# A change to a kernel

A Trainium2 kernel in raw Bass. Each change is traced through the code before it is run; then its result is given, and at the end why.

## The inputs

From the reference program:

~~~python
D_MODEL = 1024
BATCH = 1
SEQ = 128
DEPTH = 2
DEC_BATCH = 1
DEC_SEQ = 512
PAST_LEN = 128
GRID_W = 64
N_EVEN = (DEPTH + 1) // 2
N_ODD = DEPTH // 2
NORM_EPS = 1e-6
GDN_HEADS = 4
GDN_DK = 128
GDN_DV = 128
GDN_CONV_W = 5
GDN_CHUNK = 64
HY_CH = 512
HY_ORDER = 2
HY_CONV_W = 3
HY_EMB = 33
HY_BANDS = (HY_EMB - 1) // 2
HY_FILTER_HIDDEN = 64
HY_DECAY_TARGET = 1e-2
HY_SHORT_DECAY_PCT = 0.3
HY_LONG_DECAY_PCT = 1.5
GQA_HEADS = 4
GQA_KV_HEADS = 2
GQA_HEAD_DIM = 128
MLA_HEADS = 4
MLA_Q_RANK = 256
MLA_KV_RANK = 128
MLA_NOPE_DIM = 128
MLA_ROPE_DIM = 64
MLA_V_DIM = 128
ROPE_THETA = 10000.0
Q_BLOCK = 128
GDN_QK_W = GDN_HEADS * GDN_DK
GDN_W = GDN_HEADS * GDN_DV
EVEN_SPLITS = (GDN_QK_W, GDN_QK_W, GDN_W, 2 * GDN_HEADS, 2 * GDN_HEADS, GDN_W, HY_CH, HY_CH, HY_CH, HY_CH)
EVEN_IN = sum(EVEN_SPLITS)
EVEN_MIX = GDN_W + HY_CH
GQA_W = GQA_HEADS * GQA_HEAD_DIM
GQA_KV_W = GQA_KV_HEADS * GQA_HEAD_DIM
MLA_W = MLA_HEADS * MLA_V_DIM
ODD_IN = sum(ODD_SPLITS)
~~~

The reference program's inputs, by name, type and shape:

~~~text
x_prompt: float32 [1, 128, 1024]
x_sample: float32 [1, 512, 1024]
state_gdn_fwd: float32 [1, 1, 4, 128, 128]
state_gdn_bwd: float32 [1, 1, 4, 128, 128]
cache_gqa_k: float32 [1, 1, 128, 2, 128]
cache_gqa_v: float32 [1, 1, 128, 2, 128]
cache_mla_ckv: float32 [1, 1, 128, 128]
cache_mla_kpe: float32 [1, 1, 128, 64]
c: float32 [1, 1024]
c_ctx: float32 [1024]
mod_w: float32 [2, 1024, 3072]
mod_b: float32 [2, 3072]
pre_norm_g: float32 [2, 1024]
post_norm_g: float32 [2, 1024]
even_in_w: float32 [1, 1024, 4112]
gdn_conv_w: float32 [1, 5, 1536]
gdn_a_log: float32 [1, 2, 4]
gdn_dt_bias: float32 [1, 2, 4]
gdn_norm_g: float32 [1, 128]
hyena_conv_w: float32 [1, 3, 1536]
hyena_conv_b: float32 [1, 1536]
hyena_ffn_w1: float32 [1, 33, 64]
hyena_ffn_b1: float32 [1, 64]
hyena_ffn_w2: float32 [1, 64, 64]
hyena_ffn_b2: float32 [1, 64]
hyena_ffn_w3: float32 [1, 64, 2048]
hyena_sin_freq: float32 [1, 2, 64]
hyena_bias: float32 [1, 2, 512]
even_out_w: float32 [1, 1024, 1024]
odd_in_w: float32 [1, 1024, 2496]
gqa_q_norm_g: float32 [1, 128]
gqa_k_norm_g: float32 [1, 128]
mla_q_norm_g: float32 [1, 256]
mla_q_up: float32 [1, 256, 768]
mla_kv_norm_g: float32 [1, 128]
mla_kv_up: float32 [1, 128, 1024]
odd_out_w: float32 [1, 1024, 1024]
~~~

## The kernel

This version passes the check below. Parts that the changes do not touch are left out, as marked.

~~~python
import math
from contextlib import ExitStack
import numpy as np
import concourse.bass as bass
from concourse import mybir
F32 = mybir.dt.float32
I32 = mybir.dt.int32
ALU = mybir.AluOpType
ACT = mybir.ActivationFunctionType
AXX = mybir.AxisListType.X
P = 128
D = 1024
KD = D // P
LS, LP = 512, 128
NT = (LS + LP) // P
TS = LS // P
TP = TS
TOK = LS + LP
H = 4
# ... lines 20 to 24 left out
RQ, RKV, ROPE = 256, 128, 64
WC = 256
WSLOTS = 3
ZPAD = TOK + 8
CMW = TOK + 4
CMP = LS + 4
BASE = 16
LEVELS = [16, 32, 64]
GROUPS = [[0, 1], [2, 3, 4]]
CHAINS = [2 * len(g) for g in GROUPS]
EARLY = [(0, j) for j in range(8)]
LATE = [(1, j) for j in range(8)] + [(0, j) for j in range(8, 12)]
LAST = [(1, j) for j in range(8, 12)]
def row(which):
# ... lines 39 to 54 stand in the diff
         ("sums01", 4), ("in_v1", 3), ("back", 2 * NT), ("keys01", 4), ("sums23", 4), ("in_z1", 3), ("sums4", 2),
         ("tr_v", NT),
# ... lines 57 to 68 left out
UNITS = [("sample", 0), ("sample", 1), ("sample", 2), ("sample", 3), ("prompt", 0),
         ("sample", 4), ("sample", 5), ("sample", 6), ("prompt", 4), ("sample", 7)]
OUT_ORDER = [TP, 0, 1, 2, 3]
def fill_starts(fills):
    start, at = {}, 0
# ... lines 74 to 81 left out
def unit_fills(start):
    at = start["att"]
# ... lines 84 to 96 left out
def inverse_fills(start):
    sums = {0: start["sums01"], 1: start["sums01"] + 2, 2: start["sums23"], 3: start["sums23"] + 2,
            4: start["sums4"]}
    keys = {0: start["keys01"], 1: start["keys01"] + 2, 2: start["keys2"], 3: start["keys3"], 4: start["keys4"]}
# ... lines 101 to 107 left out
def constants():
# ... lines 109 to 123 left out
    half = np.arange(P) + 0.5
# ... lines 125 to 136 left out
        tt = np.linspace(0.0, 1.0, n, dtype=f32)[:, None]
# ... lines 138 to 145 left out
    for width in (128, ROPE):
        r = width // 2
        half = r // 2
# ... lines 149 to 157 left out
def program(nc, a, out, consts):
    start = fill_starts(FILLS)
    ctx = ExitStack()
    with ctx:
        def sb(name, shape, dt=F32):
            return ctx.enter_context(nc.sbuf_tensor(name, shape, dt))
        def sem(name):
            return ctx.enter_context(nc.semaphore(name))
        ps = ctx.enter_context(nc.psum_tensor("ps", [P, BANKS, 512], F32))
        ctx.enter_context(nc.allow_non_contiguous_dma("small parameter vectors"))
        hT = sb("hT", [P, KD, TOK])
        mix = sb("mix", [P, 8, TOK])
        wring = sb("wring", [P, WSLOTS, KD, WC])
        xreg = sb("xreg", [P, 2 * 4 * CMW])
        pad = sb("pad", [P, 2, ZPAD])
# ... lines 173 to 189 left out
        ab = sb("ab", [P, NT, 16])
        ostat = ab[:, :, :].rearrange("p t c -> p (t c)").rearrange("p (a t c) -> p a t c", a=2, t=NT)
        eps = sb("eps", [P, 3])
        phase = sb("phase", [P, 28704])
        def view(at, *shape):
            n = int(np.prod(shape))
            v = phase[:, at:at + n]
            if len(shape) == 1:
                return v
            names = "abcd"[:len(shape)]
            return v.rearrange(f"p ({' '.join(names)}) -> p {' '.join(names)}",
                               **{k: s for k, s in zip(names, shape)})
# ... lines 202 to 219 left out
        abw, ab_parts = view(26120, KD, 32), view(26640, TOK)
        film_w = view(26376, 264)
        h2, turns, turns_f = view(26640, TOK), view(27280, TOK), view(27920, TOK)
# ... lines 223 to 228 stand in the diff
        qT, kT = view(7680, H, TOK), view(10240, H, TOK)
        v_cm = view(23040, 4, CMW)
# ... lines 231 to 258 left out
        rr, vn, S, Sp = dec[0], dec[1], gm0[0], gm0[1]
# ... lines 260 to 262 left out
        diag1 = view(5120, 8, P)
        xn = view(23040, NT, D)
# ... lines 265 to 274 stand in the diff
        wsum = [view(12864 + 1024 * n, 4, WC) for n in range(4)]
        wsum_half = [[view(12864 + 2048 * s + 512 * n, 4, P) for n in range(4)] for s in range(2)]
        first, second, third = [view(27136 + 512 * n, 512) for n in range(3)]
        prob = [view(0, H, 640), view(2560, H, 640)]
        probT = [view(7936, NT, 512), view(10496, NT, 512)]
        GE, BE, CS, EG, NEG, TOT, KDF, GL, T0, T1, T3 = range(11)
        bank_full = [sem(f"bank_full{b}") for b in range(BANKS)]
        bank_free = [sem(f"bank_free{b}") for b in range(BANKS)]
        w_landed = [sem(f"w_landed{s}") for s in range(WSLOTS + 3)]
# ... lines 284 to 301 left out
        odd_in = sem("odd_in")
# ... lines 303 to 318 left out
        rstd_ready = sem("rstd_ready")
# ... lines 320 to 325 stand in the diff
        YQ_ready = sem("YQ_ready")
# ... lines 327 to 352 left out
        wsum_ready = sem("wsum_ready")
        middle_ready = sem("middle_ready")
        oinv_ready = sem("oinv_ready")
        onorm_ready = sem("onorm_ready")
        qpe_ready = sem("qpe_ready")
        cache_out = sem("cache_out")
        wide_zero = sem("wide_zero")
# ... lines 360 to 365 stand in the diff
        spec_f = [[start["spec%d" % (5 * o + j // 2)] + j % 2 for j in range(10)] for o in range(2)]
        row_f = {which: start[row(which)[0]] for which in EARLY + LATE + LAST}
        col_f = {which: start[col(which)[0]] for which in EARLY + LATE + LAST}
        turned_f = [start["hT0"] + n for n in range(2 * NT)], \
# ... lines 370 to 379 left out
        def bank(f):
            return ps[:, f % BANKS, :]
        def wait_full(eng, f):
            eng.wait_ge(bank_full[f % BANKS], f // BANKS + 1)
        def wait_free(eng, f):
            if f >= BANKS:
                eng.wait_ge(bank_free[f % BANKS], f // BANKS)
        def wait_drained(eng, f):
            eng.wait_ge(bank_free[f % BANKS], f // BANKS + 1)
        def full(f):
            return bank_full[f % BANKS]
        def free(f):
            return bank_free[f % BANKS]
        def wchunk(i):
            return wring[:, slot_of[i], :, :] if slot_of[i] < WSLOTS else view((0, 16960, 19008)[slot_of[i] - WSLOTS], KD, WC)
        def wait_chunk(eng, i):
            eng.wait_ge(w_landed[slot_of[i]], 16 * (slot_of[:i].count(slot_of[i]) + 1))
        PAIRS = ((1, 2), (3, 4))
        def token_rows(j):
            return v_all[:, 0:NT, :] if j == 3 else ztm[:, :, j - (j > 3), :]
        def chunk_halves(s):
            if s < 2:
                wa, wb = wchunk(chunk_of[st_f[s][6]]), wchunk(chunk_of[st_f[s][7]])
            else:
# ... lines 404 to 409 stand in the diff
            return slice(t * P, t * P + P) if t < TS else slice(CMP, CMP + P)
        def halves(ap, b):
            return ap.rearrange("p (h n two b) -> p h n two b", h=H, two=2, b=b)
        def chunk_list():
            lst = []
            mod = a["mod_w"]
            even, odd = a["even_in_w"][0], a["odd_in_w"][0]
            def modulation_chunk(which):
                return (mod[which[0]], WC * which[1], WC, row_f[which])
# ... lines 419 to 428 stand in the diff
                lst.append((even, (Q0, K0, V0)[j // 2] + WC * (j % 2), WC, f + 2))
                if j == 1:
                    lst += late
# ... lines 432 to 446 left out
        chunk_of = {}
# ... lines 448 to 450 left out
        slot_of = [i % WSLOTS for i in range(len(EARLY))]
        evens = 0
        for _, _, _, last in chunks[len(EARLY):z1_at - 4]:
# ... lines 454 to 463 left out
        def _(sp):
            w3_in = a["hyena_ffn_w3"][0].rearrange("k (o s c) -> k o s c", o=2, s=2)
            for half in range(2):
                for sign in range(2):
                    sp.dma_start(w3[64 * half:64 * half + 64, :, sign, :], w3_in[:, :, half, :]).then_inc(tap_in, 16)
# ... lines 469 to 471 left out
            def load_chunk(i):
                w, c0, n, last = chunks[i]
# ... lines 474 to 501 left out
        def _(pool):
            steps = [0]
            def chained(ins):
                steps[0] += 1
                ins.then_inc(pool_step, 1)
                pool.wait_ge(pool_step, steps[0])
# ... lines 508 to 606 left out
            pool.dma_start(x[:, TP, :], a["x_prompt"][0]).then_inc(xback_in, 16)
# ... lines 608 to 615 left out
            pool.dma_start(v_all[:, NT, :], a["cache_gqa_v"][0, 0].rearrange("t h d -> t (h d)")).then_inc(odd_in, 16)
            pool.dma_start(rope, consts["k_rope"].rearrange("(t p) n -> p t n", p=P)).then_inc(odd_in, 16)
            for n, nm in enumerate(("gqa_q_norm_g", "gqa_k_norm_g", "mla_kv_norm_g")):
                pool.dma_start(g_rows[:, n, :], a[nm].broadcast_to([P, P])).then_inc(odd_in, 16)
            pool.dma_start(q_up, a["mla_q_up"][0].rearrange("(k p) n -> p k n", p=P)).then_inc(odd_in, 16)
# ... lines 621 to 632 stand in the diff
            pool.dma_start(out["new_gqa_v"][0, 0].rearrange("t h d -> t (h d)"), v_all[:, TP, :]).then_inc(stored, 16)
            pool.dma_start(out["new_mla_ckv"][0, 0], ztm[:, TP, 4, 0:RKV]).then_inc(stored, 16)
            pool.dma_start(out["new_mla_kpe"][0, 0], ztm[:, TP, 4, RKV:RKV + ROPE]).then_inc(stored, 16)
# ... lines 636 to 649 left out
        def _(act):
            steps = [0]
            def chained(ins):
                steps[0] += 1
                ins.then_inc(act_step, 1)
                act.wait_ge(act_step, steps[0])
# ... lines 656 to 667 left out
            act.dma_start(film_w[0:33, 0:128].rearrange("k (r c) -> k r c", r=2),
                          a["hyena_ffn_w1"][0].unsqueeze(1).broadcast_to([33, 2, 64])).then_inc(film_in, 16)
            act.dma_start(pos_rows[0:33, LS:TOK], consts["k_pos_p"]).then_inc(film_in, 16)
            for half in range(2):
                at = slice(64 * half, 64 * half + 64)
                act.dma_start(film_w[at, 256:257], a["hyena_ffn_b1"][0].rearrange("(c o) -> c o", o=1))\
                   .then_inc(film_col, 16)
                act.dma_start(film_w[at, 258:260], a["hyena_sin_freq"][0].rearrange("l c -> c l")).then_inc(film_col, 16)
# ... lines 676 to 694 left out
            def take_modulation_rows(which):
                for group in (EARLY, LATE):
                    if which in group[2:]:
                        wait_full(act, col_f[group[group.index(which) - 2]])
                f = row_f[which]
                wait_full(act, f)
                nc.scalar.activation(rows_at[which], bank(f)[:, 0:WC], ACT.Copy).then_inc(free(f), 1)
# ... lines 702 to 768 left out
            def take_rows(f, n, pair=()):
                if n >= 1:
                    act.wait_ge(conv_ready, 2 * n)
                else:
                    act.wait_ge(pad_zero, 1)
                for m in range(2):
                    wait_full(act, f + m)
                    nc.scalar.activation(pad[:, m, 2:2 + LS], bank(f + m), ACT.Copy).then_inc(free(f + m), 1)
                    if m == 0 and pair:
                        take_modulation_rows(pair[0])
                wait_full(act, f + 2)
                nc.scalar.activation(pad[:, :, LS + 6:LS + 6 + LP],
                                     bank(f + 2)[:, 0:2 * P].rearrange("p (m n) -> p m n", m=2), ACT.Copy)\
                    .then_inc(free(f + 2), 1)
                if pair:
                    take_modulation_rows(pair[1])
            def take_turned(f0, dst):
# ... lines 786 to 793 stand in the diff
                        wait_full(act, f)
                        nc.scalar.activation(ab_parts[:, at], bank(f)[:, 0:at.stop - at.start], ACT.Copy)\
# ... lines 796 to 810 left out
            nc.scalar.activation(gsm[:, BE, :, :], ab[:, :, 8:16], ACT.Exp, scale=-1.0).then_inc(g_act, 1)
# ... lines 812 to 957 left out
            def square_columns(t, ns):
# ... lines 959 to 961 left out
                for n in ns:
                    lo, w = ((n * P, P) if n < 6 else (8 * P, P) if n == 6 else (6 * P, 2 * P))
# ... lines 964 to 966 left out
            def inverse_norms(pieces):
# ... lines 968 to 972 left out
                lo, hi = pieces[0][0], pieces[-1][1]
# ... lines 974 to 1005 left out
            for t in range(NT + 1):
                f = start["tr_att"] + 3 * t
                if t < NT:
# ... lines 1009 to 1012 left out
                    for k in range(2):
                        ins = nc.scalar.activation(mqT[:, k, toks(t)], bank(f)[:, (2 + k) * P:(3 + k) * P], ACT.Copy,
                                                   scale=vec1[:, 97 + k:98 + k])
                    ins.then_inc(free(f), 1)
# ... lines 1017 to 1029 stand in the diff
                    f = start["q_nope"] + h
                    wait_full(act, f)
                    nc.scalar.activation(dst[:, h, 0:LS], bank(f), ACT.Copy).then_inc(free(f), 1)
# ... lines 1033 to 1036 left out
            for t in range(NT):
                f = start["q_pe"] + t
                wait_full(act, f)
                nc.scalar.activation(qpe[:, t, :], bank(f)[:, 0:WC], ACT.Copy).then_inc(free(f), 1)
            for h in range(H):
                f = start["k_nope"] + h
                wait_full(act, f)
                nc.scalar.activation(knT[:, h, 0:LS], bank(f), ACT.Copy).then_inc(free(f), 1)
            for g in range(2):
                f = start["k_nope"] + H + g
                wait_full(act, f)
                nc.scalar.activation(knT[:, 2 * g:2 * g + 2, LS:TOK + P],
                                     bank(f).rearrange("p (h c) -> p h c", h=2), ACT.Copy).then_inc(free(f), 1)
            for t in range(NT + 1):
                f = start["v_up"] + t
                wait_full(act, f)
                nc.scalar.activation(vm[:, t, :], bank(f), ACT.Copy).then_inc(free(f), 1)
# ... lines 1054 to 1060 stand in the diff
                scale = (P if h < 4 else P + ROPE) ** -0.5
                f = units[u]["s"]
# ... lines 1063 to 1066 left out
                for g in range(4):
                    act.wait_ge(max_ready, 4 * u + g + 1)
                    keys = slice(LS, 640) if kind == "sample" else slice(0, P)
# ... lines 1070 to 1077 left out
            def take_probT(u):
                kind, h = UNITS[u]
                for k in range(5 if kind == "sample" else 1):
                    f = units[u]["t"] + k
                    wait_full(act, f)
                    nc.scalar.activation(probT[u % 2][:, k, :], bank(f), ACT.Copy).then_inc(free(f), 1)
# ... lines 1084 to 1100 left out
        def _(pe):
            def mm(o, l, r, first=True, last=True):
                return nc.tensor.matmul(o, l, r, start=first, stop=last)
            idn = ident[:, :]
# ... lines 1105 to 1116 left out
            def gather_modulation(which):
                f = row_f[which]
                wait_free(pe, f)
                pe.wait_ge(scond_ready, 2)
                i = chunk_of[f]
                wait_chunk(pe, i)
                for k in range(KD):
                    q = 32 * (k % 4)
                    ins = nc.tensor.matmul(bank(f)[q:q + 32, 0:WC], scond[:, k, :], wchunk(i)[:, k, :],
                                           start=k < 4, stop=k >= 4, tile_position=(0, q))
                ins.then_inc(full(f), 1)
            def turn_modulation(which):
                f = col_f[which]
                wait_free(pe, f)
                wait_drained(pe, row_f[which])
                for m in range(2):
                    ins = nc.tensor.transpose(bank(f)[:, m * P:m * P + P], rows_at[which][:, m * P:m * P + P], idn)
                ins.then_inc(full(f), 1)
# ... lines 1135 to 1212 left out
            waiting = []
            def project_cm(f, pair=()):
                i = chunk_of[f + 2]
                wait_chunk(pe, i)
                w = wchunk(i)
                for m in range(2):
                    wait_free(pe, f + m)
                    for k in range(KD):
                        ins = mm(bank(f + m), w[:, k, m * P:m * P + P], hT[:, k, 0:LS], k == 0, k == KD - 1)
                    ins.then_inc(full(f + m), 1)
                    if waiting:
                        turn_modulation(waiting.pop())
                    if m == 0 and pair:
                        gather_modulation(pair[0])
                        waiting.append(pair[0])
                if f == hy_rows[0]:
                    for n in range(2):
                        wait_drained(pe, turned_f[0][2 * TP + n])
                wait_free(pe, f + 2)
                for m in range(2):
                    for k in range(KD):
                        ins = mm(bank(f + 2)[:, m * P:m * P + P], w[:, k, m * P:m * P + P], hT[:, k, LS:TOK],
                                 k == 0, k == KD - 1)
                ins.then_inc(full(f + 2), 1)
# ... lines 1237 to 1242 stand in the diff
                    ins = nc.tensor.transpose(bank(f)[:, h * P:h * P + P], src(h), idn)
                ins.then_inc(full(f), 1)
# ... lines 1245 to 1253 left out
            def gather_ab():
                pe.wait_ge(ab_in, 48)
                for n, at in enumerate((slice(0, LS), slice(LS, TOK))):
                    f = start["ab"] + n
                    wait_free(pe, f)
                    for k in range(KD):
                        q = 32 * (k % 4)
                        ins = nc.tensor.matmul(bank(f)[q:q + 32, 0:at.stop - at.start], abw[:, k, :], hT[:, k, at],
                                               start=k < 4, stop=k >= 4, tile_position=(0, q))
                    ins.then_inc(full(f), 1)
            def turn_ab():
                for n, tiles in enumerate((range(TS), (TP,))):
                    f = start["tr_ab"] + n
                    wait_free(pe, f)
                    wait_drained(pe, start["ab"] + n)
# ... lines 1269 to 1281 stand in the diff
                f = start[f"fft{o}"]
                if o == 0:
# ... lines 1284 to 1290 left out
                for s in range(2):
                    wait_free(pe, f)
                    mm(bank(f), dft_p[:, s * P:s * P + P], hy_v[:, TP, :]).then_inc(full(f), 1)
# ... lines 1294 to 1526 left out
            A11, A12, A21, A22 = [hT[:, 4 * k:4 * k + 4, WC * r:WC * r + WC] for r in range(2) for k in range(2)]
# ... lines 1528 to 1537 left out
            def seven_products(s):
                X, W, V, Z, R, V2, X2, Z2 = st_f[s]
                B11, B12, B21, B22 = chunk_halves(s)
                T1, T2, T3, T4 = wsum if s < 2 else wsum_half[s % 2]
                S1, S2, S3, S4 = mixed
# ... lines 1543 to 1584 left out
            for t in range(NT + 1):
                f = start["tr_att"] + 3 * t
                if t < NT:
                    pe.wait_ge(onorm_ready, t + 1)
                    turn4(f, lambda h: ztm[:, t, h // 2, (h % 2) * P:(h % 2) * P + P])
# ... lines 1590 to 1596 stand in the diff
                    wait_free(pe, f)
# ... lines 1598 to 1604 stand in the diff
            for h in range(H):
                f = start["q_nope"] + h
# ... lines 1607 to 1632 left out
            for t in range(NT + 1):
                f = start["v_up"] + t
                wait_free(pe, f)
                mm(bank(f), ckvT[:, toks(t)], kw[:, :, P:2 * P]).then_inc(full(f), 1)
            for t in range(NT):
                f = start["tr_qpe"] + t
                if t < TS:
                    pe.wait_ge(qpe_ready, t + 1)
                else:
# ... lines 1642 to 1669 stand in the diff
                f = units[u]["t"]
                if u == 0:
# ... lines 1672 to 1676 left out
            def values(u):
                kind, h0 = UNITS[u]
# ... lines 1679 to 1684 left out
                if kind == "sample":
                    for k in range(5):
                        ins = mm(bank(f), vals(h0, k if k < TS else NT), probT[u % 2][:, k, :], k == 0, k == 4)
                else:
                    for g in range(4):
# ... lines 1690 to 1696 stand in the diff
                turn_probabilities(u)
                if u + 2 < len(UNITS):
# ... lines 1699 to 1712 left out
        def _(dve):
            steps = [0]
            def chained(ins):
                steps[0] += 1
                ins.then_inc(dve_step, 1)
                dve.wait_ge(dve_step, steps[0])
# ... lines 1719 to 1727 left out
            lo = two_pi - hi
            dve.wait_ge(film_col, 16 * 4)
            ts(film_w[:, 260:262], film_w[:, 258:260], 1.0 / two_pi, None, ALU.mult)
            for layer in range(2):
# ... lines 1732 to 1736 left out
                pieces = [(start[("film", "film2")[layer]] + n, c0, c1) for n, (c0, c1) in enumerate(((0, LS), (LS, TOK)))]
# ... lines 1738 to 1756 left out
            def take_modulation(which):
                layer, j = which
                f = col_f[which]
                to = modc_l[layer][:, 2 * j:2 * j + 2, :]
                wait_full(dve, f)
                nc.vector.tensor_reduce(to, bank(f)[:, 0:2 * P].rearrange("p (m q c) -> p m c q", m=2, q=4)[:, :, 0:2, :],
                                        AXX, ALU.add).then_inc(free(f), 1)
                wait_drained(dve, f)
                tt(to, to, vec1[:, 24 * layer + 2 * j:24 * layer + 2 * j + 2].unsqueeze(2).broadcast_to([P, 2, 2]),
                   ALU.add).then_inc(mod_ready, 1)
                modulated.append(which)
                dve.wait_ge(mod_ready, len(modulated))
# ... lines 1769 to 1783 left out
            def scale_factors(layer):
                stt(acol_l[layer][:, :, :], modc_l[layer][:, 8:16, :], 1.0,
                    vec1[:, 48 + 8 * layer:56 + 8 * layer].unsqueeze(2).broadcast_to([P, KD, 2]),
                    ALU.add, ALU.mult).then_inc(acol_ready, 1)
# ... lines 1788 to 1791 left out
            def split_pairs(pairs):
# ... lines 1793 to 1799 left out
                for (first, second, lo, hi, swap), done in zip(pairs, low):
                    dve.wait_ge(dve_step, done)
# ... lines 1802 to 1824 left out
            nc.vector.memset(pad[:, :, :], 0.0).then_inc(pad_zero, 1)
            def modulate_x(layer, places):
                for n in places:
# ... lines 1828 to 1830 left out
                    for k in range(4, KD):
                        c = 0 if t < TS else 1
                        ins = ts(hT[:, k, toks(t)], bank(f)[:, (k - 4) * P:(k - 4) * P + P],
                                 acol_l[layer][:, k, c:c + 1], modc_l[layer][:, k, c:c + 1], ALU.mult, ALU.add)
                    ins.then_inc(free(f), 1)
# ... lines 1836 to 1842 stand in the diff
                        src = pad[:, m, 2 - width // 2 + j:2 - width // 2 + j + CMW]
# ... lines 1844 to 1848 left out
                        elif j < width - 1:
                            chained(stt(o, src, w, o, ALU.mult, ALU.add))
                        else:
                            stt(o, src, w, o, ALU.mult, ALU.add).then_inc(conv_ready, 1)
# ... lines 1853 to 1864 stand in the diff
                        f = start["tr_ab"] + g
                        wait_full(dve, f)
                        parts = bank(f)[:, 0:tiles * P].rearrange("p (t q c) -> p t c q", t=tiles, q=4)[:, :, 0:16, :]
                        nc.vector.tensor_reduce(ab[:, t:t + tiles, :], parts, AXX, ALU.add).then_inc(free(f), 1)
# ... lines 1869 to 1872 left out
            for o in range(2):
# ... lines 1874 to 1891 left out
                for half in (upper, lower):
# ... lines 1893 to 1902 left out
                    dve.wait_ge(Y_ready, 3 * o + (1 if half is upper else 2))
# ... lines 1904 to 1907 left out
                tt(YP[:, 3, :], U1[:, 0, :], U1[:, 1, :], ALU.subtract).then_inc(Ysum_ready, 1)
# ... lines 1909 to 2010 left out
            def invert_blocks(n):
# ... lines 2012 to 2023 left out
                done = [mark(ins)] * 2
# ... lines 2025 to 2047 left out
            def merge_level(g, l):
                chains, nch = g["chains"], len(g["chains"])
                fl, b = g["levels"][l], LEVELS[l]
                for m, (t, d) in enumerate(chains):
                    wait_full(dve, fl + m)
                    at = 160 + 64 * (len(LEVELS) * d + l)
# ... lines 2054 to 2163 left out
            def sum_chunks(s):
                B11, B12, B21, B22 = chunk_halves(s)
                T1, T2, T3, T4 = wsum if s < 2 else wsum_half[s % 2]
# ... lines 2167 to 2177 left out
            def sum_rows():
                A11, A12, A21, A22 = [hT[:, 4 * k:4 * k + 4, WC * r:WC * r + WC] for r in range(2) for k in range(2)]
                S1, S2, S3, S4 = mixed
# ... lines 2181 to 2199 left out
            def add_middle(s):
                X, W, V, Z, R, V2, X2, Z2 = st_f[s]
# ... lines 2202 to 2205 left out
                wait_drained(dve, V)
                add_products(s, Z, result_block(s, 1, 1), third, False)
                add_products(s, Z, block_of(s, second), second)
            def add_last(s):
                X, W, V, Z, R, V2, X2, Z2 = st_f[s]
                add_products(s, V2, result_block(s, 1, 0), third)
                add_products(s, X2, result_block(s, 0, 0), first)
                wait_drained(dve, Z)
# ... lines 2214 to 2243 left out
            def norm_latent(t):
                z = ztm[:, t, :, :].rearrange("p j c -> p (j c)")
                ins = scale_columns(t, ((8 * P, 1, P, 6, 2), (6 * P, 1, 2 * P, 7, None)))
                if t < TS:
# ... lines 2248 to 2254 stand in the diff
            sum_rows()
            add_middle(0)
# ... lines 2257 to 2264 left out
            dve.wait_ge(odd_in, 160)
# ... lines 2266 to 2289 left out
            for t in range(NT):
                f = start["tr_att"] + 3 * t
                wait_full(dve, f)
                nc.vector.tensor_copy(oq[:, :, toks(t)], heads(bank(f))).then_inc(free(f), 1)
            for t in range(TS):
                wait_drained(dve, start["q_pe"] + t)
                rotate(qpe[:, t, :], 4, ROPE, rope[:, t, 2 * P:2 * P + ROPE],
                       rope[:, t, 2 * P + ROPE:2 * P + 2 * ROPE]).then_inc(qpe_ready, 1)
# ... lines 2298 to 2372 left out
    arrays, ins, outs, tables = {}, {}, {}, {}
# ... lines 2374 to 2376 left out
        ins[name] = nc.dram_tensor(f"in_{name}", v.shape, mybir.dt.from_np(v.dtype), kind="ExternalInput").ap()
# ... lines 2378 to 2385 left out
~~~

## The check

Each version is built for the chip and then run in the instruction-level simulator with its race detector on. The run must end, and the outputs must be finite and agree with the reference within bounds. A version can fail by a data race, a semaphore race, a deadlock, NaN or inf, wrong values, a read of memory that it has not written, or a refusal by the build. The simulator fills memory that was never written with NaN and refuses most reads of bytes that still belong to an earlier tile.

## Change 1, to the kernel above

~~~diff
--- before.py
+++ after.py
@@ -39,16 +39,17 @@
     return ("row%d.%d" % which, 1)
 def col(which):
     return ("col%d.%d" % which, 1)
-def with_two(name, n):
-    return [(name, 3), row(LATE[n]), col(LATE[n]), row(LATE[n + 1]), col(LATE[n + 1])]
+def with_two(name, n, fills=3):
+    return [(name, fills), row(LATE[n]), col(LATE[n]), row(LATE[n + 1]), col(LATE[n + 1])]
+SEVEN = (1, 2, 3, 4)
 SPEC_PAIRS = [("spec%d" % n, 2) for n in range(10)]
 FILLS = [("film", 2), ("vectors", 2), ("film2", 2), ("filt0", 2 * NT), row((0, 0)), ("filt1", 2 * NT),
          col((0, 0)), row((0, 1)), row((0, 2))] \
     + SPEC_PAIRS[0:2] + [col((0, 1)), col((0, 2)), row((0, 3))] + SPEC_PAIRS[2:3] + [col((0, 3)), row((0, 4))] \
     + SPEC_PAIRS[3:5] + [col((0, 4)), row((0, 5))] + SPEC_PAIRS[5:6] + [col((0, 5)), row((0, 6))] \
     + SPEC_PAIRS[6:8] + [col((0, 6)), row((0, 7))] + SPEC_PAIRS[8:9] + [col((0, 7))] + SPEC_PAIRS[9:10] \
-    + [("hT0", 2 * NT)] + with_two("hv0", 0) + [("ab", 2)] + with_two("hv1", 2) + [("tr_ab", 2)] + with_two("hx10", 4) + [("tr_hv", NT)] \
-    + with_two("hx11", 6) + with_two("hx20", 8) \
+    + [("hT0", 2 * NT)] + with_two("hv0", 0) + [("ab", 2)] + with_two("hv1", 2, 7) + [("tr_ab", 2)] + with_two("hx10", 4, 7) + [("tr_hv", NT)] \
+    + with_two("hx11", 6, 7) + with_two("hx20", 8, 7) \
     + [("tr_hx", NT), ("fft0", 10), ("hx21", 3), ("hg0", 3), ("fft0_back", 5), ("fft1", 10), ("hg1", 3),
        ("in_q0", 3), ("fft1_back", 5)] + with_two("in_q1", 10) + [
          ("in_k0", 3), ("cumsum", 1), ("tr_q", NT), ("in_k1", 3), ("in_v0", 3), ("tr_k", NT),
@@ -223,6 +224,10 @@
         rows_at = {which: pflat[:, WC * (n % 2):WC * (n % 2) + WC] for n, which in enumerate(EARLY)}
         rows_at.update({which: mflat[:, (1024, 2304)[n % 2]:(1280, 2560)[n % 2]] for n, which in enumerate(LATE)})
         rows_at.update({which: mflat[:, WC * n:WC * n + WC] for n, which in enumerate(LAST)})
+        HALF = TOK // 2
+        even_mixed = [view(at, 4, HALF) for at in (2816, 9728, 16896, 18944)]
+        even_wsum = [view(23552 + 512 * n, 4, P) for n in range(4)]
+        even_first, even_second, even_third = [view(27400 + HALF * n, HALF) for n in range(3)]
         YP = xreg[:, 0:NT * 512].rearrange("p (t n) -> p t n", t=NT)
         YQ = xreg[:, NT * 512:2 * NT * 512].rearrange("p (t n) -> p t n", t=NT)
         q_tm, k_tm, v_tm = view(0, NT, 512), view(2560, NT, 512), view(5120, NT, 512)
@@ -265,10 +270,11 @@
         ztm, v_all = view(0, NT, 5, WC), view(6400, NT + 1, WC)
         rope, g_rows = view(7936, TS, 384), view(9472, 3, P)
         q_up, kv_up = view(9856, 2, 768), view(11392, 1024)
-        c_k, c_ckv, c_kpe = view(12416, 2 * P), view(12672, P), view(12800, ROPE)
+        c_k, c_ckv, c_kpe = view(12416, 2 * P), view(12672, P), view(12800, 2 * ROPE)
         oq, ok = view(13056, H, TOK), view(15616, 2, TOK + P)
         mqT, ckvT = view(17152, 2, TOK), view(18432, TOK + P)
         qnT, qpT = view(19200, H, TOK), view(21760, H, TOK)
+        qflat = view(24320, NT * WC)
         qpe, knT = view(24320, NT, WC), view(25600, H, TOK + P)
         vm, kpT = hflat[:, 0:3072].rearrange("p (t n) -> p t n", t=NT + 1), hflat[:, 3072:3072 + TOK + P]
         mixed = [view(23040 + 1024 * n, 4, 2 * P) for n in range(4)]
@@ -320,6 +326,9 @@
         xn_ready = sem("xn_ready")
         pad_zero = sem("pad_zero")
         conv_ready = sem("conv_ready")
+        even_mixed_ready = sem("even_mixed_ready")
+        even_wsum_ready = sem("even_wsum_ready")
+        even_middle_ready = sem("even_middle_ready")
         cm_ready = sem("cm_ready")
         Y_ready = sem("Y_ready")
         Ysum_ready = sem("Ysum_ready")
@@ -360,6 +369,7 @@
         max_ready = sem("max_ready")
         prob_ready = sem("prob_ready")
         hy_rows = [start[name] for name in ("hv0", "hv1", "hx10", "hx11", "hx20", "hx21")]
+        hy_last = [f + (6 if n in SEVEN else 2) for n, f in enumerate(hy_rows)]
         hy_gates = [start["hg0"], start["hg1"]]
         tr_hy = [start["tr_hv"], start["tr_hx"]]
         qkv_f = [start[f"in_{c}{j}"] for c in "qkv" for j in range(2)]
@@ -404,6 +414,11 @@
                 w = wchunk(chunk_of[st_f[s][7]])
                 wa, wb = w[:, :, 0:P], w[:, :, P:2 * P]
             return wa[:, 0:4, :], wb[:, 0:4, :], wa[:, 4:8, :], wb[:, 4:8, :]
+        def even_quarters(n):
+            w = wchunk(chunk_of[hy_last[n]])
+            return w[:, 0:4, 0:P], w[:, 0:4, P:2 * P], w[:, 4:8, 0:P], w[:, 4:8, P:2 * P]
+        def rope_rows(t):
+            return slice(ROPE * (t % 2), ROPE * (t % 2) + ROPE)
         def toks(t):
             return slice(t * P, t * P + P)
         def cols(t):
@@ -419,10 +434,9 @@
             lst += [modulation_chunk(which) for which in EARLY]
             late = [modulation_chunk(which) for which in LATE]
             columns = [c0 + WC * half for c0 in (HV0, HX10, HX20) for half in range(2)]
-            for n, f in enumerate(hy_rows):
-                lst.append((even, columns[n], WC, f + 2))
-                if n < 5:
-                    lst += [late.pop(0), late.pop(0)]
+            lst.append((even, columns[0], WC, hy_last[0]))
+            for n in range(5):
+                lst += [late.pop(0), (even, columns[n + 1], WC, hy_last[n + 1]), late.pop(0)]
             for half, f in enumerate(hy_gates):
                 lst.append((even, HG0 + WC * half, WC, f + 2))
             for j, f in enumerate(qkv_f):
@@ -621,12 +635,10 @@
             pool.dma_start(kv_up, a["mla_kv_up"][0]).then_inc(odd_in, 16)
             pool.dma_start(c_k, a["cache_gqa_k"][0, 0].rearrange("t h d -> t (h d)")).then_inc(odd_in, 16)
             pool.dma_start(c_ckv, a["cache_mla_ckv"][0, 0]).then_inc(odd_in, 16)
-            pool.dma_start(c_kpe, a["cache_mla_kpe"][0, 0]).then_inc(odd_in, 16)
+            pool.dma_start(c_kpe.rearrange("p (r c) -> p r c", r=2),
+                           a["cache_mla_kpe"][0, 0].unsqueeze(1).broadcast_to([P, 2, ROPE])).then_inc(odd_in, 16)
             wait_full(pool, st_f[5][7])
-            nc.gpsimd.memset(kpT[ROPE:P, :], 0.0).then_inc(wide_zero, 1)
-            pool.wait_ge(wide_zero, 1)
-            nc.gpsimd.memset(qpT[ROPE:P, :, :], 0.0).then_inc(wide_zero, 1)
-            pool.wait_ge(wide_zero, 2)
+            nc.gpsimd.memset(qpT, 0.0).then_inc(wide_zero, 1)
             pool.wait_ge(onorm_ready, NT)
             wait_drained(pool, in_f[5][NT - 1])
             pool.dma_start(out["new_gqa_k"][0, 0].rearrange("t h d -> t (h d)"), ztm[:, TP, 2, :]).then_inc(stored, 16)
@@ -786,8 +798,19 @@
                 for t in range(NT):
                     wait_full(act, f0 + t)
                     nc.scalar.activation(dst[:, t, :], bank(f0 + t), ACT.Copy).then_inc(free(f0 + t), 1)
+            def copy_even_first(n):
+                f = hy_rows[n]
+                wait_full(act, f)
+                if n > SEVEN[0]:
+                    wait_drained(act, hy_rows[n - 1] + 5)
+                nc.scalar.activation(even_first, bank(f)[:, 0:HALF], ACT.Copy).then_inc(free(f), 1)
             for n in range(5):
-                take_rows(hy_rows[n], n, LATE[2 * n:2 * n + 2])
+                if n in SEVEN:
+                    copy_even_first(n)
+                    take_modulation_rows(LATE[2 * n])
+                    take_modulation_rows(LATE[2 * n + 1])
+                else:
+                    take_rows(hy_rows[n], n, LATE[2 * n:2 * n + 2])
                 if n == 0:
                     for g, at in enumerate((slice(0, LS), slice(LS, TOK))):
                         f = start["ab"] + g
@@ -1017,13 +1040,13 @@
                     f += 1
                     wait_full(act, f)
                     nc.scalar.activation(ckvT[:, toks(t)], bank(f)[:, 0:P], ACT.Copy)
-                    nc.scalar.activation(kpT[0:ROPE, toks(t)], bank(f)[0:ROPE, P:2 * P], ACT.Copy).then_inc(free(f), 1)
+                    nc.scalar.activation(kpT[:, toks(t)], bank(f)[:, P:2 * P], ACT.Copy).then_inc(free(f), 1)
                 else:
                     wait_full(act, f)
                     nc.scalar.activation(ok[:, :, toks(t)], bank(f)[:, 0:2 * P].rearrange("p (h c) -> p h c", h=2),
                                          ACT.Copy)
                     nc.scalar.activation(ckvT[:, toks(t)], bank(f)[:, 2 * P:3 * P], ACT.Copy)
-                    nc.scalar.activation(kpT[0:ROPE, toks(t)], bank(f)[0:ROPE, 3 * P:4 * P], ACT.Copy)\
+                    nc.scalar.activation(kpT[:, toks(t)], bank(f)[:, 3 * P:4 * P], ACT.Copy)\
                         .then_inc(free(f), 1)
             for n, dst in ((0, qnT),):
                 for h in range(H):
@@ -1054,7 +1077,9 @@
             for t in range(NT):
                 f = start["tr_qpe"] + t
                 wait_full(act, f)
-                nc.scalar.activation(qpT[0:ROPE, :, toks(t)], bank(f)[0:ROPE, :].rearrange("p (h c) -> p h c", h=H),
+                half = rope_rows(t)
+                act.wait_ge(wide_zero, 1)
+                nc.scalar.activation(qpT[half, :, toks(t)], bank(f)[half, :].rearrange("p (h c) -> p h c", h=H),
                                      ACT.Copy).then_inc(free(f), 1)
             def exponentials(u):
                 kind, h = UNITS[u]
@@ -1237,6 +1262,32 @@
                 if pair:
                     gather_modulation(pair[1])
                     waiting.append(pair[1])
+            def even_product(f, w, rows_):
+                wait_free(pe, f)
+                for k in range(4):
+                    ins = mm(bank(f)[:, 0:HALF], w[:, k, :], rows_[:, k, :], k == 0, k == 3)
+                ins.then_inc(full(f), 1)
+            def project_seven(n):
+                wait_chunk(pe, chunk_of[hy_last[n]])
+                X, W, V, Z, V2, X2, Z2 = [hy_rows[n] + i for i in range(7)]
+                A11, A12, A21, A22 = [hT[:, 4 * k:4 * k + 4, HALF * r:HALF * r + HALF] for r in range(2) for k in range(2)]
+                B11, B12, B21, B22 = even_quarters(n)
+                T1, T2, T3, T4 = even_wsum
+                S1, S2, S3, S4 = even_mixed
+                even_product(X, B11, A11)
+                turn_modulation(waiting.pop())
+                pe.wait_ge(even_mixed_ready, 4)
+                pe.wait_ge(even_wsum_ready, 4 * (n - SEVEN[0]) + 4)
+                even_product(W, T2, S2)
+                even_product(V, T3, S3)
+                gather_modulation(LATE[2 * n])
+                even_product(Z, T1, S1)
+                even_product(V2, T4, A22)
+                turn_modulation(LATE[2 * n])
+                even_product(X2, B21, A12)
+                even_product(Z2, B22, S4)
+                gather_modulation(LATE[2 * n + 1])
+                waiting.append(LATE[2 * n + 1])
             def turn4(f, src):
                 wait_free(pe, f)
                 for h in range(H):
@@ -1269,13 +1320,14 @@
                     for t in tiles:
                         ins = nc.tensor.transpose(bank(f)[:, t % TS * P:t % TS * P + P], ab_parts[:, toks(t)], idn)
                     ins.then_inc(full(f), 1)
-            for n in range(3):
-                project_cm(hy_rows[n], LATE[2 * n:2 * n + 2])
-                if n < 2:
-                    (gather_ab, turn_ab)[n]()
+            project_cm(hy_rows[0], LATE[0:2])
+            gather_ab()
+            project_seven(1)
+            turn_ab()
+            project_seven(2)
             turn_hyena(0)
-            for n in range(3, 5):
-                project_cm(hy_rows[n], LATE[2 * n:2 * n + 2])
+            project_seven(3)
+            project_seven(4)
             turn_modulation(waiting.pop())
             turn_hyena(1)
             for o in range(2):
@@ -1590,7 +1642,7 @@
                     turn4(f + 1, lambda h: ztm[:, t, 2 + h // 2, (h % 2) * P:(h % 2) * P + P])
                     wait_free(pe, f + 2)
                     nc.tensor.transpose(bank(f + 2)[:, 0:P], ztm[:, t, 4, 0:P], idn)
-                    nc.tensor.transpose(bank(f + 2)[0:ROPE, P:2 * P], ztm[:, t, 4, P:P + ROPE], idn)\
+                    nc.tensor.transpose(bank(f + 2)[:, P:2 * P], ztm[:, t, 4, P:2 * P], idn)\
                         .then_inc(full(f + 2), 1)
                 else:
                     pe.wait_ge(odd_in, 160)
@@ -1598,7 +1650,7 @@
                     for h in range(2):
                         nc.tensor.transpose(bank(f)[:, h * P:h * P + P], c_k[:, h * P:h * P + P], idn)
                     nc.tensor.transpose(bank(f)[:, 2 * P:3 * P], c_ckv, idn)
-                    nc.tensor.transpose(bank(f)[0:ROPE, 3 * P:4 * P], c_kpe, idn).then_inc(full(f), 1)
+                    nc.tensor.transpose(bank(f)[:, 3 * P:4 * P], c_kpe, idn).then_inc(full(f), 1)
             wait_drained(pe, start["tr_att"] + 3 * NT)
             qw = q_up.rearrange("p k (h c) -> p k h c", h=H)
             kw = kv_up.rearrange("p (h c) -> p h c", h=H)
@@ -1642,28 +1694,45 @@
                     wait_drained(pe, start["q_pe"] + t)
                 wait_free(pe, f)
                 for h in range(H):
-                    ins = nc.tensor.transpose(bank(f)[0:ROPE, h * P:h * P + P], qpe[:, t, h * ROPE:(h + 1) * ROPE], idn)
+                    if t % 2:
+                        src = qflat[:, WC * t + (h - 1) * ROPE:WC * t + (h + 1) * ROPE]
+                        ins = nc.tensor.transpose(bank(f)[:, h * P:h * P + P], src, idn)
+                    else:
+                        ins = nc.tensor.transpose(bank(f)[0:ROPE, h * P:h * P + P], qpe[:, t, h * ROPE:(h + 1) * ROPE],
+                                                  idn)
                 ins.then_inc(full(f), 1)
             def scores(u):
                 kind, h0 = UNITS[u]
                 f = units[u]["s"]
-                def product(o, h, q, keys):
+                def rope_product(o, h, t, keys):
+                    half = rope_rows(t)
+                    return nc.tensor.matmul(o, qpT[half, h - 4, toks(t)], kpT[half, keys], start=False, stop=True,
+                                            tile_position=(half.start, 0))
+                def product(o, h, t, keys):
                     if h < 4:
-                        return mm(o, oq[:, h, q], ok[:, h // 2, keys])
-                    mm(o, qnT[:, h - 4, q], knT[:, h - 4, keys], True, False)
-                    return mm(o, qpT[:, h - 4, q], kpT[:, keys], False, True)
+                        return mm(o, oq[:, h, toks(t)], ok[:, h // 2, keys])
+                    mm(o, qnT[:, h - 4, toks(t)], knT[:, h - 4, keys], True, False)
+                    return mm(o, qpT[:, h - 4, toks(t)], kpT[:, keys], False, True)
                 if kind == "sample":
                     wait_free(pe, f)
                     for g in range(4):
-                        ins = product(bank(f)[:, g * P:g * P + P], h0, toks(g), toks(NT))
+                        ins = product(bank(f)[:, g * P:g * P + P], h0, g, toks(NT))
                     ins.then_inc(full(f), 1)
-                    for g in range(4):
-                        wait_free(pe, f + 1 + g)
-                        product(bank(f + 1 + g), h0, toks(g), slice(0, LS)).then_inc(full(f + 1 + g), 1)
+                    if h0 < 4:
+                        for g in range(4):
+                            wait_free(pe, f + 1 + g)
+                            product(bank(f + 1 + g), h0, g, slice(0, LS)).then_inc(full(f + 1 + g), 1)
+                    else:
+                        for pair in ((0, 1), (2, 3)):
+                            for g in pair:
+                                wait_free(pe, f + 1 + g)
+                                mm(bank(f + 1 + g), qnT[:, h0 - 4, toks(g)], knT[:, h0 - 4, 0:LS], True, False)
+                            for g in pair:
+                                rope_product(bank(f + 1 + g), h0, g, slice(0, LS)).then_inc(full(f + 1 + g), 1)
                 else:
                     wait_free(pe, f)
                     for g in range(4):
-                        ins = product(bank(f)[:, g * P:g * P + P], h0 + g, toks(TP), toks(TP))
+                        ins = product(bank(f)[:, g * P:g * P + P], h0 + g, TP, toks(TP))
                     ins.then_inc(full(f), 1)
             def turn_probabilities(u):
                 kind, h0 = UNITS[u]
@@ -1690,7 +1759,6 @@
                         ins = mm(bank(f)[:, g * P:g * P + P], vals(h0 + g, TP), probT[u % 2][:, 0, g * P:g * P + P])
                 ins.then_inc(full(f), 1)
             wait_drained(pe, start["tr_qpe"] + NT - 1)
-            pe.wait_ge(wide_zero, 2)
             scores(0)
             scores(1)
             for u in range(len(UNITS)):
@@ -1836,7 +1904,11 @@
             dve.wait_ge(acol_ready, 1)
             modulate_x(0, range(NT))
             def convolve(f, width, w0, b0, dst, m0):
-                wait_drained(dve, f + 2)
+                if f in [hy_rows[n] for n in SEVEN]:
+                    for last in (f + 4, f + 5, f + 6):
+                        wait_drained(dve, last)
+                else:
+                    wait_drained(dve, f + 2)
                 for m in range(2):
                     o = dst[:, m0 + m, :]
                     for j in range(width):
@@ -1853,12 +1925,69 @@
             def convolve_hyena(n):
                 convolve(hy_rows[n], 3, 60 + 4 * (n // 2), 96 + 4 * (n // 2),
                          (cm[:, 0, :, :], cm[:, 1, :, :], hy_x2)[n // 2], 2 * (n % 2))
+            def sum_even_rows():
+                A11, A12, A21, A22 = [hT[:, 4 * k:4 * k + 4, HALF * r:HALF * r + HALF] for r in range(2) for k in range(2)]
+                S1, S2, S3, S4 = even_mixed
+                for f in turned_f[0]:
+                    wait_drained(dve, f)
+                tt(S1, A21, A22, ALU.add).then_inc(even_mixed_ready, 1)
+                tt(S3, A11, A21, ALU.subtract).then_inc(even_mixed_ready, 1)
+                dve.wait_ge(even_mixed_ready, 1)
+                tt(S2, S1, A11, ALU.subtract).then_inc(even_mixed_ready, 1)
+                dve.wait_ge(even_mixed_ready, 3)
+                tt(S4, A12, S2, ALU.subtract).then_inc(even_mixed_ready, 1)
+            def sum_even_chunk(n):
+                B11, B12, B21, B22 = even_quarters(n)
+                T1, T2, T3, T4 = even_wsum
+                done = 4 * (n - SEVEN[0])
+                if done:
+                    wait_full(dve, hy_rows[n - 1] + 4)
+                wait_chunk(dve, chunk_of[hy_last[n]])
+                tt(T3, B22, B12, ALU.subtract).then_inc(even_wsum_ready, 1)
+                tt(T1, B12, B11, ALU.subtract).then_inc(even_wsum_ready, 1)
+                dve.wait_ge(even_wsum_ready, done + 2)
+                tt(T2, B22, T1, ALU.subtract).then_inc(even_wsum_ready, 1)
+                dve.wait_ge(even_wsum_ready, done + 3)
+                tt(T4, B21, T2, ALU.subtract).then_inc(even_wsum_ready, 1)
+            def add_rows(f, r, m, other, signal):
+                pieces = [(0, 0, HALF)] if r == 0 else [(HALF, 0, LS - HALF), (LS + 4, LS - HALF, LP)]
+                for at, lo, w in pieces:
+                    ins = tt(pad[:, m, 2 + at:2 + at + w], bank(f)[:, lo:lo + w], other[:, lo:lo + w], ALU.add)
+                ins.then_inc(signal, 1)
+            def add_even_middle(n):
+                X, W, V, Z, V2, X2, Z2 = [hy_rows[n] + i for i in range(7)]
+                wait_drained(dve, X)
+                wait_full(dve, W)
+                tt(even_second, bank(W)[:, 0:HALF], even_first, ALU.add).then_inc(free(W), 1)
+                wait_drained(dve, W)
+                wait_full(dve, V)
+                tt(even_third, bank(V)[:, 0:HALF], even_second, ALU.add).then_inc(free(V), 1)
+                wait_drained(dve, V)
+                wait_full(dve, Z)
+                add_rows(Z, 1, 1, even_third, even_middle_ready)
+                tt(even_second, bank(Z)[:, 0:HALF], even_second, ALU.add).then_inc(free(Z), 1)
+                wait_full(dve, V2)
+                add_rows(V2, 1, 0, even_third, free(V2))
+            def add_even_last(n):
+                X, W, V, Z, V2, X2, Z2 = [hy_rows[n] + i for i in range(7)]
+                wait_full(dve, X2)
+                add_rows(X2, 0, 0, even_first, free(X2))
+                wait_drained(dve, Z)
+                wait_full(dve, Z2)
+                add_rows(Z2, 0, 1, even_second, free(Z2))
+            sum_even_rows()
+            take_modulation(LATE[0])
+            sum_even_chunk(1)
             for n in range(5):
-                if n >= 1:
+                if n in SEVEN:
                     take_modulation(LATE[2 * n - 1])
-                if n == 4:
-                    scale_factors(1)
-                take_modulation(LATE[2 * n])
+                    if n == 4:
+                        scale_factors(1)
+                    add_even_middle(n)
+                    if n + 1 in SEVEN:
+                        sum_even_chunk(n + 1)
+                    take_modulation(LATE[2 * n])
+                    add_even_last(n)
                 convolve_hyena(n)
                 if n == 1:
                     for g, (t, tiles) in enumerate(((0, TS), (TP, 1))):
@@ -2248,7 +2377,8 @@
                     chained(ins)
                     ins = rotate(z[:, 9 * P:9 * P + ROPE], 1, ROPE, rope[:, t, 2 * P:2 * P + ROPE],
                                  rope[:, t, 2 * P + ROPE:2 * P + 2 * ROPE])
-                ins.then_inc(onorm_ready, 1)
+                chained(ins)
+                nc.vector.tensor_copy(z[:, 9 * P + ROPE:10 * P], z[:, 9 * P:9 * P + ROPE]).then_inc(onorm_ready, 1)
                 dve.wait_ge(onorm_ready, t + 1)
             sum_chunks(0)
             modulate_x(1, (NT - 1,))
~~~

### Trace

1. Hunks in order.
 - `with_two` takes a fill count; hv1, hx10, hx11 and hx20 take seven PSUM fills instead of three.
 - New views: `even_mixed`, `even_wsum`, `even_first/second/third`.
 - `c_kpe` grows from 64 to 128 columns; `qflat` aliases `qpe`.
 - Three semaphores, `hy_last`, `even_quarters` and `rope_rows` are new, and the chunk list is reordered.
 - Pool: the `c_kpe` DMA is doubled by broadcast, the `kpT` memset goes, and `qpT` is cleared whole with one increment of `wide_zero`.
 - Act: `copy_even_first`, 128-row `kpT` copies, half-row `qpT` copies.
 - PE: `project_seven`, wide transposes, row-tiled rope products, removed `wide_zero` wait.
 - DVE: row sums, chunk sums, product additions, changed `convolve` waits, duplicated kpe columns.

2. Algebra of the seven products. X=A11·B11, W=S2·T2, V=S3·T3, Z=S1·T1, V2=A22·T4, X2=A12·B21, Z2=S4·B22. With T4=B21-T2, `even_second`=X+W and `even_third`=X+W+V. Then Z+third is C22, V2+third is C21, X2+first is C11, and Z2+(Z+second) is C12. The `add_rows` calls write exactly those (r, m) pairs. For r=1, tokens 320..511 land at pad 322..513 and the prompt at 518..645, matching `LS + 6`. The values are right.

3. Can the bank reuse block? Let f be hv1's first fill. Before it stand hv0 at f-9..f-7, row/col L0 at f-6/f-5, row/col L1 at f-4/f-3, and ab at f-2/f-1. Z at f+3 needs col L0 drained, which DVE does before the loop. X2 at f+5 needs col L1, turned right after X and drained at n=1. Row L2 at f+7 needs f-1, drained by Act at n=0. Col L2 at f+8 reuses X's bank after `copy_even_first`.
 A middle trip, hx10: X is f+13 and needs f+5, drained in `add_even_last(1)`; Z2 is f+19 and needs tr_ab at f+11, drained after `convolve(1)`. The last trip, hx20: X is f+40; row L8 at f+47 needs col L7 at f+39, turned after that trip's X and drained at its start. No cycle appears.

4. Does the chunk order starve `sum_even_chunk`? The order is H0, L0, H1, L1, L2, H2, L3, L4, H3. H2 follows L2 in the list, and L1 is gathered at the end of `project_cm(hy_rows[0])`, before DVE needs H2. The slot assignment in lines 454 to 463 is left out, so nothing is claimed about it. The printed order gives no blockage.

5. Are temporaries overwritten early? `even_first` for n=2 waits `hy_rows[1] + 5` drained, its last reader. `even_wsum` for n+1 waits V2 full, the last product reading T4; T1, T2 and T3 were read earlier, and the Trainium skill's TensorE page states that matmuls complete in program order. `even_second` and `even_third` each have a drained wait between write and read. `convolve` waits all of f+4, f+5 and f+6. S2 waits count 1 and S4 waits count 3, so their DVE inputs are complete. `xn` spans 23040..28160 and overlaps `even_wsum`, but it is written only in layer 1, after the last read of `even_wsum`. These close. Other users of the four `even_mixed` regions lie partly in omitted lines.

6. Rope halves. For odd t, `src` spans (h-1)·64 to (h+1)·64, placing head h on rows 64..127. At t=1, h=0 it begins at column 192 of tile 0, inside `qflat` and after tile 0's rotation. `kpT` carries kpe in both halves, for the cache through `c_kpe` and for the tiles through the new `tensor_copy`, which follows a chained wait. The zero half of `qpT` makes the 128-row product right. `act.wait_ge(wide_zero, 1)` precedes the copies, and PE waits for their drain before scores. Row tiles at positions 0 and 64 go to different banks, and 64-row operands start on partitions 0 and 64. The PSUM page's collision case of two row tiles in one bank is avoided. Closed.

7. Does the widened `c_kpe` still fit? Its neighbours are `c_k` at 12416..12672, `c_ckv` at 12672..12800, and `c_kpe`, formerly 12800..12864. Now `view(12800, 2 * ROPE)` covers 12800..12928. The next listed view, `oq`, begins at 13056, but `wsum = [view(12864 + 1024 * n, 4, WC) ...]` begins at 12864. `wsum[0]` is 12864..13888, and `wsum_half[0][0]` also starts at 12864. So columns 12864..12928, 256 bytes on every partition, now belong to both.

8. Does an order keep the two apart? Pool issues `pool.dma_start(c_kpe.rearrange(...), ...)` and only afterwards runs `wait_full(pool, st_f[5][7])`. That is the wait for the final product of the last seven-product group, so the DMA is not held behind the products using the sums. Could the load instead be forced before them? DVE runs `sum_chunks(0)`, then `modulate_x(1, ...)`, `sum_rows()` and `add_middle(0)`, and only afterwards `dve.wait_ge(odd_in, 160)`. PE's printed `odd_in` wait is in the attention transposes, after the products. The ten loads make 160, so that count covers `c_kpe`, but too late to order the first writes of `wsum[0]`.

9. Consequences of that overlap. For s=0, `T1` is `wsum[0]`: DVE writes it and PE reads it as a product operand. The DMA may write its first 64 columns before, between or after those accesses. Depending on timing, T1 carries cache data. The DMA page ties landing only to the completion semaphore, so issue position supplies no order. Earlier Pool waits are in omitted lines; the late wait on `st_f[5][7]` and the late DVE wait leave no printed edge in either direction.

10. Forecast. The even-layer products, bank rotation and row tiling trace clean. The fault met is the unordered DMA write into bytes shared with `wsum[0]`, which the race detector would report ahead of any comparison of values. The remaining doubt is an omitted wait on either side.

Verdict before the run: it fails with a data race (chance of passing: 8 in 100).

### Result

The version failed with a data race.

~~~text
RaceCondition: Single-core race (core 0)
WRITE(phase) without proper synchronization with prior op READ(phase) which is DVE instruction #855, but this WRITE is only synchronized with DVE instructions through #851. The current op is SDMA packets on SWDGE queue 0 (qPoolDynamic) engines 0,1,2,3,4,5,6,7,8,9,10,11,12,13,14,15 (#28 on engine 0).
Prior Instruction I-7302 : DVE TensorTensor wait:S[wsum_ready]>=2 out=[dt.float32@phase_set+13888:[[28704, 128], [1, 1024]]] in=[dt.float32@wring_set+1024:[[6144, 128], [1, 1024]], dt.float32@phase_set+12864:[[28704, 128], [1, 1024]]] op=AluOpType.subtract  update:S[wsum_ready]++1
Current Instruction I-420 :  PL DMACopy out=[dt.float32@phase_set+12800:[[28704, 128], [64, 2], [1, 64]]] in=[dt.float32@in_cache_mla_kpe_set:[[64, 128], [0, 2], [1, 64]]] queue=qPoolDynamic mode=Copy oob_is_err=True cce_op=AluOpType.bypass single_packet=False ant_dge_precooked=False  update:S[odd_in]+=16
~~~

## Trying a fix

Steps 7 to 9 found this: the current write, I-420, covers columns 12800 to 12928; the prior read, I-7302, takes `wsum[0]` at 12864 for `T2`. Pool knows DVE only through #851, not #855. The second half needs a load after the products, with its own count.

~~~diff
--- before.py
+++ after.py
@@ -636,7 +636,8 @@
             pool.dma_start(c_k, a["cache_gqa_k"][0, 0].rearrange("t h d -> t (h d)")).then_inc(odd_in, 16)
             pool.dma_start(c_ckv, a["cache_mla_ckv"][0, 0]).then_inc(odd_in, 16)
-            pool.dma_start(c_kpe.rearrange("p (r c) -> p r c", r=2),
-                           a["cache_mla_kpe"][0, 0].unsqueeze(1).broadcast_to([P, 2, ROPE])).then_inc(odd_in, 16)
+            pool.dma_start(c_kpe[:, 0:ROPE], a["cache_mla_kpe"][0, 0]).then_inc(odd_in, 16)
             wait_full(pool, st_f[5][7])
+            pool.wait_ge(odd_in, 160)
+            pool.dma_start(c_kpe[:, ROPE:2 * ROPE], a["cache_mla_kpe"][0, 0]).then_inc(odd_in, 16)
             nc.gpsimd.memset(qpT, 0.0).then_inc(wide_zero, 1)
             pool.wait_ge(onorm_ready, NT)
@@ -1646,5 +1647,5 @@
                         .then_inc(full(f + 2), 1)
                 else:
-                    pe.wait_ge(odd_in, 160)
+                    pe.wait_ge(odd_in, 176)
                     wait_free(pe, f)
                     for h in range(2):
~~~

The early load ends at 12864 again, and the late one follows `st_f[5][7]`, behind the products that read `T1`. Pool's wait for 160 orders the eleventh increment after the ten that DVE counts; PE waits for 176 before transposing `c_kpe`. A deadlock would need the attention transposes ahead of that product, which the printed order contradicts. Left-out users of columns 12864 to 12928 and a hidden second fault in the rope halves remain the risk. Chance of passing: 82 in 100.

The patched version passed the check.

The run confirms that the split load closes the race and that the eleventh increment brings neither a deadlock nor a semaphore race in the simulator; the patched version was not run on a chip. The patch cures the fault. It gives up the single broadcast load and the second half's overlap with the products. A Pool copy of the first half, placed after the same waits and awaited by PE, would be another place to mend; no run tested it.

## Why change 1 failed

Two accesses to the same bytes need an order whenever one of them writes; that rule comes from the check's race detector. The Trainium skill's DMA page adds that landing is known only by the full completion count, so a DMA's place in the code does not by itself tell when its write has landed.

Before the change no order was needed here: `c_kpe` ended at 12864, exactly where `wsum[0]` began, and the two shared no byte.

On a chip (not run) the DMA could replace part of T1 before T2 or the PE product reads it, giving wrong values.

The trace in hindsight. The forecast was right, and step 7 decided it: its bounds recount correctly. Step 8 named the right waits, and ten loads do make 160. Step 9's "before, between or after" stands, but the message narrows "before": the DMA is ordered behind DVE #851. Its "issue position supplies no order" is too broad: a place after a wait holds the DMA's start behind what that wait covers, which is also how the patch orders the late load. The doubt in steps 9 and 10 about an omitted wait is settled: an order through left-out lines exists, but it reaches too early. Steps 4 and 5 left slot assignment and other users of `even_mixed` to unprinted lines; the patched version keeps both unchanged, and it passed.

To carry over. When a view in a hand-laid buffer is widened, compare its new columns with the range of every view of that buffer, not just the next one listed, and where bytes are shared check that any two accesses to them, one of which writes, are ordered.
